# A change to a kernel

A Trainium2 kernel in raw Bass. Each change is traced through the code before it is run; then its result is given, and at the end why.

## The inputs

From the reference program:

~~~python
D_MODEL = 1024
BATCH = 1
SEQ = 512
DEPTH = 1
DN_HEADS = 4
DN_HEAD_DIM = 128
DN_WIDTH = DN_HEADS * DN_HEAD_DIM
CONV_WIDTH = 4
CHUNK = 64
SWA_HEADS = 8
SWA_KV_HEADS = 2
SWA_GROUP = SWA_HEADS // SWA_KV_HEADS
SWA_HEAD_DIM = 64
SWA_WIDTH = SWA_HEADS * SWA_HEAD_DIM
SWA_KV_WIDTH = SWA_KV_HEADS * SWA_HEAD_DIM
WINDOW = 128
MIX_WIDTH = DN_WIDTH + SWA_WIDTH
IN_SIZES = (3 * DN_WIDTH, DN_WIDTH, DN_HEADS, DN_HEADS, SWA_WIDTH, SWA_KV_WIDTH, SWA_KV_WIDTH)
IN_COLS = sum(IN_SIZES)
N_EXPERTS = 32
TOP_K = 4
D_FF = D_MODEL
SWIGLU_ALPHA = 1.702
SWIGLU_LIMIT = 7.0
MOE_BLOCK = 128
EPS = 1e-6
NEG = -1e30
DEPTH_2 = 2
N_MIXERS = 2
N_Q_HEADS = 8
N_KV_HEADS = 2
HEAD_DIM = D_MODEL // N_Q_HEADS
Q_PER_KV = N_Q_HEADS // N_KV_HEADS
ROT_DIM = HEAD_DIM // 4
ROPE_THETA = 500000.0
BLOCK = 128
D_RNN = 3 * D_MODEL // 2
N_RNN_BLOCKS = 16
RNN_BLOCK_W = D_RNN // N_RNN_BLOCKS
CONV_W = 4
CONV_LEFT = 2
LRU_C = 8.0
D_FF_2 = 4 * D_MODEL
DN_ALPHA = (2.0 * DEPTH_2) ** 0.25
def setup_inputs(seed=0):
    out = dict(first_inputs(seed))
    for name, value in second_inputs(seed + 1).items():
        if name != "x":
            out[name + "_2"] = value
    return out
def setup_inputs(seed=0):
    import zlib
    import numpy as np
    out = dict(_drawn_inputs(seed))
    spreads = {}
    factors = {'norm1_w': 4.923,
     'dn_norm_w': 6.085,
     'q_norm_w': 8.0,
     'k_norm_w': 8.0,
     'sinks': 102.767,
     'norm2_w': 3.078,
     'b_router': 3.99,
     'b_up': 8.0,
     'b_down': 48.4,
     'attn_sinks_2': 64.0,
     'rnn_conv_b_2': 3.176,
     'rnn_b_a_2': 59.2,
     'rnn_b_x_2': 23.728}
    for name, (base, spread) in spreads.items():
        noise = np.random.default_rng([zlib.crc32(name.encode()), seed]).standard_normal(out[name].shape)
        drawn = base * np.exp(spread * noise) if base else spread * noise
        out[name] = jnp.asarray(drawn.astype(out[name].dtype))
    for name, factor in factors.items():
        out[name] = (out[name] * factor).astype(out[name].dtype)
    return out
~~~

## The kernel

This version passes the check below. Parts that the changes do not touch are left out, as marked.

~~~python
from contextlib import ExitStack
import numpy as np
import concourse.bass as bass
from concourse import mybir
ALU = mybir.AluOpType
ACT = mybir.ActivationFunctionType
AX_X = mybir.AxisListType.X
F32 = mybir.dt.float32
BF16 = mybir.dt.bfloat16
I32 = mybir.dt.int32
U32 = mybir.dt.uint32
P = 128
T = 512
TT = T // P
D = 1024
KT = D // P
CH = 512
# ... lines 18 to 21 left out
SH, SG, SD = 8, 2, 64
# ... lines 23 to 30 left out
QH, KH, HD = 8, 2, 128
QK = QH // KH
ROT = HD // 4
RW, RB = 96, 16
LRU_C = 8.0
# ... lines 36 to 67 left out
def build(nc, A, out, dbg=None):
    ctx = ExitStack()
    sems = {}
    def S(name):
        if name not in sems:
            sems[name] = ctx.enter_context(nc.semaphore(name))
        return sems[name]
    with ctx:
# ... lines 76 to 80 left out
        X = sb("X", [P, TT, D])
        hT = sb("hT", [P, KT, T])
        slots = sb("slots", [P, 6, KT, CH])
        work = sb("work", [P, 13312])
        stage = sb("stage", [P, D])
        tmp = sb("tmp", [P, D])
# ... lines 87 to 89 left out
        ident = sb("ident", [P, P])
# ... lines 91 to 94 left out
        small = sb("small", [P, 256])
# ... lines 96 to 98 left out
        ps = ctx.enter_context(nc.psum_tensor("ps", [P, 8, CH], F32))
# ... lines 100 to 106 left out
        def load(sp, s, src, dst=None):
            sp.wait_ge(freed[s], loads[s] + 1)
            sp.dma_start(slots[:, s] if dst is None else dst, src).then_inc(landed[s], 16)
# ... lines 110 to 146 left out
        def ada_sp(sp):
            sp.dma_start(ada_bias, A["b_ada"]).then_inc(S("ada_bias_in"), 16)
            w = A["w_ada"][0]
            with sp.Fori(0, 2) as i:
                for s in range(6):
                    sp.wait_ge(freed[s], i + 1)
                    sp.dma_start(slots[:, s], wview(w[:, bass.ds(i * 6 * CH + s * CH, CH)])).then_inc(landed[s], 16)
            with sp.Fori(0, 4) as i:
                for s in range(6):
                    sp.wait_ge(freed[s], i + 3)
                    sp.dma_start(slots[:, s], wview(w2v[i, :, s * CH:(s + 1) * CH])).then_inc(landed[s], 16)
                sp.wait_ge(S("ada_bias2_used"), i + 1)
                sp.dma_start(ada_bias2, b2v[bass.ds(i, 1), :]).then_inc(S("ada_bias_in"), 16)
# ... lines 160 to 201 left out
        def ada_act(a):
# ... lines 203 to 206 left out
            with a.Fori(0, N_ADA // 2) as i:
                for b in range(2):
                    a.wait_ge(S("ada_acc_free"), i * 2 + b + 3)
                    a.wait_ge(S("ada_out"), i * 32 + b * 16 + 16)
                    a.copy(ada_row[:, b], ps[0:1, b]).then_inc(S("ada_row_free"), 1)
                    a.drain()
                    a.dma_start(mod_dram[:, bass.ds(i * 2 * CH + b * CH, CH)], ada_row[:, b]).then_inc(S("ada_out"), 16)
# ... lines 214 to 218 left out
        def mod_load(sp, key, scale_at, shift_at, gate_at, norm=None):
            for dst, at in ((modA, scale_at), (modB, shift_at), (modG, gate_at)):
                sp.dma_start(dst[:], mod_dram[0:1, at:at + D].broadcast_to([P, D])).then_inc(S("mod_in"), 16)
            if norm is not None:
                sp.dma_start(tmp[:], norm.broadcast_to([P, D])).then_inc(S("mod_in"), 16)
        def rms_scales_dve(v, key):
# ... lines 225 to 227 left out
            v.tensor_scalar(small[:, 4:8], small[:, 0:4], 1.0 / D, EPS, ALU.mult, ALU.add).then_inc(S("var"), 1)
# ... lines 229 to 231 left out
        def rms_scales_act(a, key):
            a.wait_ge(S("var"), before("var", key) + 1)
            a.activation(small[:, 8:12], small[:, 4:8], ACT.Sqrt).then_inc(S("sd"), 1)
        def norm_dve(v, key, rms, store=None):
# ... lines 236 to 241 left out
            with v.Fori(0, TT) as t:
# ... lines 243 to 250 left out
                v.tensor_tensor(stage[:], stage[:], modB[:], ALU.add).then_inc(S("stage_ready"), 1)
# ... lines 252 to 325 left out
        def proj_act(a):
            for j in range(12):
                a.wait_ge(S("conv_ready"), j + 1)
                a.activation(qkvT[:, j], stage[:, (j % 2) * CH:(j % 2 + 1) * CH], ACT.Silu).then_inc(S("conv_silu"), 1)
# ... lines 330 to 364 left out
        def dn1_pe(pe):
            for j in range(8):
# ... lines 367 to 369 left out
                pe.matmul(ps[:, j % 2], ones[:], stage[:, (j % 2) * CH:(j % 2 + 1) * CH], start=True, stop=True).then_inc(S("sq_sum"), 1)
# ... lines 371 to 385 left out
        def dn1_act(a):
            for j in range(8):
                if j >= 2:
                    a.wait_ge(S("sq_sum"), j - 1)
                a.activation(stage[:, (j % 2) * CH:(j % 2 + 1) * CH], qkvT[:, j], ACT.Square).then_inc(S("sq_ready"), 1)
# ... lines 391 to 397 left out
            a.activation(g_s[0:C, 32:64], g_s[0:C, 32:64], ACT.Ln, bias=1.0).then_inc(S("sp_ln"), 1)
            a.activation(beta, g_s[0:C, 64:96], ACT.Sigmoid).then_inc(S("beta_ready"), 1)
            a.wait_ge(S("gcum_product"), 2)
            a.copy(grow.rearrange("p (b s) c -> p b (s c)", b=4), ps[:, 0:4]).then_inc(S("grow_out"), 1)
            a.wait_ge(S("dec_diff"), 1)
            a.activation(dec, dec, ACT.Exp).then_inc(S("dec_exp"), 1)
            a.wait_ge(S("dec_diff"), 2)
            a.activation(dec, dec, ACT.Exp).then_inc(S("dec_exp"), 1)
# ... lines 406 to 410 left out
            a.activation(grow, grow, ACT.Exp).then_inc(S("exps"), 1)
        gab_abs = g_s[0:C, 32:64]
        def dn1_act_norm(a, j):
# ... lines 414 to 417 left out
            a.activation(tmp[:, (j % 2) * CH:(j % 2 + 1) * CH], ps[:, j % 2], ACT.Sqrt, scale=f, bias=epsc[:, 0:1] if j < 4 else epsc[:, 1:2]).then_inc(S("norm_used"), 1)
        def dn1_dve(v):
# ... lines 420 to 438 left out
            v.tensor_tensor(hn(g_s[0:C, 0:32]), hn(g_s[0:C, 0:32]), consts16[0:C, 8:12].unsqueeze(1).broadcast_to([C, NC, 4]), ALU.mult).then_inc(S("g_ready"), 1)
            v.drain()
            gm = tinvT
            v.tensor_tensor(gm, g_s[0:C, 0:32].unsqueeze(2).broadcast_to([C, NS, C]),
                            upper[0:C, 0:C].unsqueeze(1).broadcast_to([C, NS, C]), ALU.mult).then_inc(S("gmask_ready"), 1)
# ... lines 444 to 461 left out
            v.tensor_tensor(dec, grow[0:C], gc, ALU.subtract).then_inc(S("grow_used"), 1)
# ... lines 463 to 468 left out
            v.wait_ge(S("exps"), 1)
# ... lines 470 to 533 left out
        def dn2_dve(v):
# ... lines 535 to 537 left out
            for n in range(NC):
# ... lines 539 to 551 left out
                v.tensor_tensor(vnew, usb, ps[0:C, 4].rearrange("p (h d) -> p h d", h=DH), ALU.subtract).then_inc(S("v_new"), 1)
# ... lines 553 to 558 left out
        def dn2_act(a):
            for n in range(NC):
                a.wait_ge(S("o_ps"), n + 1)
                a.copy(otok[(n % 2) * C:(n % 2 + 1) * C, n // 2], ps[0:C, 5]).then_inc(S("o_out"), 1)
        def mixer_loads(sp):
# ... lines 564 to 566 left out
            sp.dma_start(sinks[:, 0:SH], A["sinks"].broadcast_to([P, SH])).then_inc(S("dnw_in"), 16)
            sp.dma_start(sinks[:, SH:2 * SH], A["attn_sinks_2"].broadcast_to([P, SH])).then_inc(S("dnw_in"), 16)
        dnw = sb("dnw", [P, DD])
        qnw = sb("qnw", [P, 2 * SD])
        sinks = sb("sinks", [P, 2 * SH])
# ... lines 572 to 589 left out
        def dn3_act(a):
            a.wait_ge(S("var"), before("var", "dn") + 1)
            a.activation(o_ss, o_ss, ACT.Sqrt).then_inc(S("sd"), 1)
        swb = scratch[:, 0:2048].rearrange("p (h n) -> p h n", h=SH)
        lg = scratch[:, 2048:4096].rearrange("p (h n) -> p h n", h=SH)
# ... lines 595 to 601 left out
        def sw_load(sp):
            sp.dma_start(swb, A["k_swbias"].rearrange("p (h n) -> p h n", h=SH)).then_inc(S("swb_in"), 16)
        def sw_dve(v):
# ... lines 605 to 608 left out
            with v.Fori(0, TT) as t:
# ... lines 610 to 612 left out
                v.tensor_reduce(small[:, 0:NH], sq.rearrange("p (h d) -> p h d", d=SD), AX_X, ALU.add)
                v.drain()
                v.tensor_scalar(small[:, 0:NH], small[:, 0:NH], 1.0 / SD, EPS, ALU.mult, ALU.add).then_inc(S("sw_ms"), 1)
                v.wait_ge(S("sw_rms"), t + 1)
                v.reciprocal(small[:, 0:NH], small[:, 0:NH])
                v.drain()
                qn = sqn[:, 0:512].rearrange("p (j g d) -> p g j d", j=SQ, g=SG)
                v.tensor_tensor(qn, swtok[:, t, 0:512].rearrange("p (g j d) -> p g j d", g=SG, j=SQ),
                                small[:, 0:SH].rearrange("p (g j) -> p g j", g=SG).unsqueeze(3).broadcast_to([P, SG, SQ, SD]), ALU.mult)
                kn = sqn[:, 512:640].rearrange("p (g d) -> p g d", g=SG)
                v.tensor_tensor(kn, swtok[:, t, 512:640].rearrange("p (g d) -> p g d", g=SG),
                                small[:, SH:NH].unsqueeze(2).broadcast_to([P, SG, SD]), ALU.mult)
                v.drain()
                q8 = sqn[:, 0:512].rearrange("p (h d) -> p h d", d=SD)
                v.tensor_tensor(q8, q8, qnw[:, 0:SD].unsqueeze(1).broadcast_to([P, SH, SD]), ALU.mult)
                v.tensor_tensor(kn, kn, qnw[:, SD:2 * SD].unsqueeze(1).broadcast_to([P, SG, SD]), ALU.mult)
# ... lines 629 to 634 left out
                v.tensor_copy(kTw[:, P:2 * P], ps[:, 5, 0:P]).then_inc(S("att_qk_ready"), 1)
                v.wait_ge(S("att_scores"), t + 1)
                v.scalar_tensor_tensor(lg.rearrange("p h n -> p (h n)"), ps[:, 0:4].rearrange("p b n -> p (b n)"), SD ** -0.5, swb.rearrange("p h n -> p (h n)"), ALU.mult, ALU.add)
                v.drain()
                v.tensor_scalar(lg[:, :, 0:P], lg[:, :, 0:P], edge[:, bass.ds(t, 1)], None, ALU.add)
                v.drain()
                v.tensor_reduce(small[:, 16:24], lg, AX_X, ALU.max)
# ... lines 642 to 653 stand in the diff
                v.drain()
                v.wait_ge(S("att_pv"), t + 1)
                v.tensor_tensor(mixed[:, t, CH:2 * CH].rearrange("p (h d) -> p h d", h=SH), ps[:, 4].rearrange("p (h d) -> p h d", h=SH),
                                small[:, 32:40].unsqueeze(2).broadcast_to([P, SH, SD]), ALU.mult).then_inc(S("att_tile_done"), 1)
        edge = sb("edge", [P, TT])
        def sw_act(a):
            with a.Fori(0, TT) as t:
# ... lines 661 to 667 stand in the diff
        def sw_pe(pe):
            pe.nop().then_inc(S("att_tile_done"), 1)
            with pe.Fori(0, TT) as t:
                pe.wait_ge(S("att_normed"), t + 1)
                for j in range(4):
                    pe.transpose(ps[:, 4, j * P:(j + 1) * P], sqn[:, j * P:(j + 1) * P], ident[:])
                pe.transpose(ps[:, 5, 0:P], sqn[:, 512:640], ident[:]).then_inc(S("att_turned"), 1)
                pe.wait_ge(S("att_qk_ready"), t + 1)
                for h in range(SH):
# ... lines 677 to 679 left out
                pe.wait_ge(S("att_exp"), t + 1)
                for j in range(16):
                    h, b = j // 2, j % 2
                    ins = pe.transpose(ps[:, j // 4, (j % 4) * P:(j % 4 + 1) * P], lg[:, h, b * P:(b + 1) * P], ident[:])
                ins.then_inc(S("att_pturned"), 1)
                pe.wait_ge(S("att_pT"), t + 1)
                for h in range(SH):
# ... lines 687 to 690 left out
                pe.wait_ge(S("att_tile_done"), t + 2)
# ... lines 692 to 695 left out
        def turn_tiles_dve(v, key, src):
            with v.Fori(0, TT) as t:
                v.wait_ge(S("stage_free"), t + 1 + before("stage_free", key))
                v.tensor_copy(stage[:], src[:, t]).then_inc(S("stage_ready"), 1)
        def pair_sp(sp, w, s0):
            for h in range(2):
                load(sp, s0 + h, wview(w[:, h * CH:(h + 1) * CH]))
        def pair_pe(pe, key, s0):
            for h in range(2):
# ... lines 705 to 710 left out
                pe.drain().then_inc(freed[s0 + h], 1)
        def pair_dve_residual(v, key):
            v.nop().then_inc(S("bank_free"), TT)
            for h in range(2):
                for t in range(TT):
                    v.wait_ge(S("product"), before("product", key) + h * TT + t + 1)
                    c = slice(h * CH, (h + 1) * CH)
                    v.tensor_tensor(stage[:, 0:CH], ps[:, t], modG[:, c], ALU.mult).then_inc(S("bank_free"), 1)
# ... lines 719 to 794 left out
        def route_dve(v):
# ... lines 796 to 804 left out
            v.tensor_scalar(small[:, 0:4], top[:, :, 0], -1.0, None, ALU.mult).then_inc(S("route_step"), 1)
# ... lines 806 to 810 left out
            v.tensor_reduce(mask, oneh.rearrange("p (t j) e -> p t e j", t=TT), AX_X, ALU.add).then_inc(S("route_step"), 1)
# ... lines 812 to 827 left out
            v.tensor_reduce(ov[0:E, 1:2], ov[0:E, 2:5], AX_X, ALU.add).then_inc(S("route_step"), 1)
# ... lines 829 to 862 left out
        def h2_pool(g, key):
            g.nop().then_inc(S("h2_tile"), 1)
            with g.Fori(0, TT) as t:
                g.wait_ge(S("stage_ready"), t + 1 + before("stage_ready", key))
                g.dma_start(h2_dram[bass.ds(t * P, P), :], stage[:]).then_inc(S("h2_out"), 16)
# ... lines 868 to 889 left out
        def moe_sp_first(sp):
            for s in range(6):
                sp.wait_ge(freed[s], loads[s] + 1)
                sp.dma_start(slots[:, s], moe_w(0, s)).then_inc(landed[s], 16)
        def moe_sp(sp):
            nb = blocks(sp)
            with sp.Fori(1, nb) as b:
                e = sp.value_load(tab[0:1, bass.ds(b, 1)], min_val=0, max_val=E - 1)
                for s in range(6):
                    sp.wait_ge(freed[s], b + (loads[s] + 1))
                    sp.dma_start(slots[:, s], moe_w(e, s)).then_inc(landed[s], 16)
# ... lines 901 to 904 left out
        def moe_gather(g, b, n):
            row = g.value_load(tab[0:1, bass.ds(b, 1)] if not isinstance(b, int) else tab[0:1, b:b + 1], min_val=0, max_val=LROWS - P)
            g.dma_start(idxA[:], list_dram[bass.ds(row, P), :]).then_inc(S("idxA_in"), 16)
# ... lines 908 to 910 left out
            g.indirect_dma_start(xg, None, h2_dram, bass.IndirectOffsetOnAxis(ap=idxA[:, 0:1], axis=0)).then_inc(S("xg_in"), 16)
            return row
        def moe_pool(g):
# ... lines 914 to 917 left out
            with g.Fori(0, nb) as b:
# ... lines 919 to 922 left out
                g.dma_start(idxB[:], list_dram[bass.ds(row, P), :]).then_inc(S("idxB_in"), 16)
# ... lines 924 to 980 left out
        def moe_act(a):
            a.nop().then_inc(S("moe_turned_out"), 2)
            for j in range(2):
                a.wait_ge(S("moe_turned"), j + 1)
                a.copy(xgT[:, 4 * j:4 * j + 4].rearrange("p k n -> p (k n)"), ps[:, 6 + j]).then_inc(S("moe_turned_out"), 1)
            nb = blocks(a)
            with a.Fori(0, nb) as b:
                def out(j, dst, half):
                    a.wait_ge(S("moe_turned"), b * 4 + (j + 3))
                    a.copy(dst[:, 4 * half:4 * half + 4].rearrange("p k n -> p (k n)"), ps[:, 6 + j % 2]).then_inc(S("moe_turned_out"), 1)
                def sig(h):
                    a.wait_ge(S("g_clipped"), b * 2 + (h + 1))
                    a.activation(sbuf_, gbuf, ACT.Sigmoid, scale=ALPHA).then_inc(S("sig_ready"), 1)
# ... lines 994 to 999 left out
        def moe_dve(v):
# ... lines 1001 to 1004 left out
            with v.Fori(0, nb) as b:
                v.tensor_copy(ohb[:], ohE[:, bass.ds(b, 1)].broadcast_to([96, P])).then_inc(S("ohb_ready"), 1)
# ... lines 1007 to 1043 left out
        def ln_loads(sp, key, i, s):
            sp.dma_start(tmp[:], A["ln_g_2"][i, s:s + 1].broadcast_to([P, D])).then_inc(S("ln_in"), 16)
# ... lines 1046 to 1072 left out
        def ln_act(a, key):
            a.wait_ge(S("var"), before("var", key) + 1)
            a.activation(small[:, 8:12], small[:, 4:8], ACT.Sqrt).then_inc(S("sd"), 1)
# ... lines 1076 to 1080 left out
        qtok = work[:, 0:6144].rearrange("p (t n) -> p t n", t=TT)
        kTa = work[:, 6144:7680].rearrange("p (g n) -> p g n", g=KH)
        qTb = work[:, 7680:8704].rearrange("p (h n) -> p h n", h=QH)
        glog = work[:, 8704:10240].rearrange("p (h n) -> p h n", h=QK)
        gpT = work[:, 10240:11776].rearrange("p (j n) -> p j n", j=12)
        gqb = work[:, 11776:13312].rearrange("p (t n) -> p t n", t=TT)
        rope = modA[:, 0:TT * ROT].rearrange("p (t b n) -> p t b n", t=TT, b=2)
        rt = tmp[:, 0:640].rearrange("p (b h n) -> p b h n", b=4, h=10)
        vpad = scratch[:, 4096:5632].rearrange("p (b n) -> p b n", b=6)
        def at_loads(sp):
            sp.dma_start(rope, A["k_rope"].rearrange("p (t b n) -> p t b n", t=TT, b=2)).then_inc(S("at_in"), 16)
            sp.dma_start(gqb, A["k_gqbias"].rearrange("p (t n) -> p t n", t=TT)).then_inc(S("at_in"), 16)
        def at_pe(pe):
            for s in range(3):
                take(pe, s)
                for t in range(TT):
                    pe.wait_ge(S("bank_free"), before("bank_free", "at") + s * TT + t + 1)
                    for k in range(KT):
                        ins = pe.matmul(ps[:, t], hT[:, k, t * P:(t + 1) * P], slots[:, s, k], start=k == 0, stop=k == KT - 1)
# ... lines 1100 to 1102 left out
            for g in range(KH):
                for t in range(TT):
                    ins = pe.transpose(ps[:, 4 + g, t * P:(t + 1) * P], qtok[:, t, QH * HD + g * HD:QH * HD + (g + 1) * HD], ident[:])
            ins.then_inc(S("k_turned"), 1)
            with pe.Fori(0, TT) as t:
                pe.wait_ge(S("att_normed"), t + (TT + 1))
                for h in range(QH):
                    ins = pe.transpose(ps[:, 6 + h // 4, (h % 4) * P:(h % 4 + 1) * P], stage[:, h * HD:(h + 1) * HD], ident[:])
# ... lines 1111 to 1129 stand in the diff
                for t in range(TT):
                    v.wait_ge(S("product"), before("product", "at") + s * TT + t + 1)
                    v.tensor_copy(qtok[:, t, s * CH:(s + 1) * CH], ps[:, t]).then_inc(S("bank_free"), 1)
            v.wait_ge(S("at_in"), 32)
            v.memset(kTa, 0.0)
            v.drain()
            H = ROT // 2
            for t in range(TT):
                q = qtok[:, t, 0:1280].rearrange("p (h d) -> p h d", d=HD)
# ... lines 1139 to 1146 left out
                v.tensor_tensor(q1, rt[:, 0], rt[:, 1], ALU.subtract)
# ... lines 1148 to 1151 left out
            v.tensor_copy(kTa[:, :, P:P + T], ps[:, 4:6])
            v.memset(vpad[:, 0], 0.0)
            v.memset(vpad[:, 5], 0.0)
            v.tensor_copy(vpad[:, 1:5], qtok[:, :, 1280:1536])
            v.drain()
# ... lines 1157 to 1194 stand in the diff
                for t in range(TT):
                    v.wait_ge(S("product"), before("product", key) + h * TT + t + 1)
                    v.tensor_copy(Y[:, t, h * CH:(h + 1) * CH], ps[:, t]).then_inc(S("bank_free"), 1)
        h1T = work[:, 0:4096].rearrange("p (m n) -> p m n", m=8)
        NB = 4
        def mlp_sp(sp, i):
            w1, w2 = A["mlp_w1_2"][i], A["mlp_w2_2"][i]
            with sp.Fori(0, NB) as b:
                for s in range(2):
                    sp.wait_ge(freed[s], b + (loads[s] + 1))
                    sp.dma_start(slots[:, s], wview(w1[:, bass.ds(b * 2 * CH + s * CH, CH)])).then_inc(landed[s], 16)
                for s in range(2):
                    sp.wait_ge(freed[2 + s], b + (loads[2 + s] + 1))
                    sp.dma_start(slots[:, 2 + s], wview(w2[bass.ds(b * D, D), s * CH:(s + 1) * CH])).then_inc(landed[2 + s], 16)
            for s in range(4):
                loads[s] += NB
        def mlp_pe(pe, key):
            with pe.Fori(0, NB) as b:
                for s in range(2):
                    pe.wait_ge(landed[s], b * 16 + (16 * uses[s] + 16))
                    for m in range(4):
                        pe.wait_ge(S("hid_free"), b * 8 + (s * 4 + m + 1) + before("hid_free", key))
                        for k in range(KT):
                            ins = pe.matmul(ps[:, m], slots[:, s, k, m * P:(m + 1) * P], hT[:, k, :], start=k == 0, stop=k == KT - 1)
# ... lines 1219 to 1221 left out
                for s in range(2):
                    pe.wait_ge(landed[2 + s], b * 16 + (16 * uses[2 + s] + 16))
                    for t in range(TT):
                        pe.wait_ge(S("out_free"), b * 8 + (s * 4 + t + 1) + before("out_free", key))
                        for k in range(KT):
                            ins = pe.matmul(ps[:, 4 + t], h1T[:, k, t * P:(t + 1) * P], slots[:, 2 + s, k], start=k == 0, stop=k == KT - 1)
# ... lines 1228 to 1231 left out
        def mlp_act(a, key):
            a.nop().then_inc(S("hid_free"), 4)
            with a.Fori(0, NB) as b:
                for j in range(8):
                    a.wait_ge(S("hid"), b * 8 + (j + 1) + before("hid", key))
                    a.wait_ge(S("relu_free"), b * 8 + (j + 1) + before("relu_free", key))
                    a.activation(stage[:, (j % 2) * CH:(j % 2 + 1) * CH], ps[:, j % 4], ACT.Relu).then_inc(S("hid_free"), 1)
# ... lines 1239 to 1257 left out
        xr = work[0:RW, 0:8192].rearrange("p (n t) -> p n t", n=RB)
        uu, aa = stage[0:RW, 0:CH], stage[0:RW, CH:2 * CH]
        rr, bb = tmp[0:RW, 0:CH], tmp[0:RW, CH:2 * CH]
        hf, hb = modA[0:RW, 0:CH], modA[0:RW, CH:2 * CH]
        wg = work[0:RW, 8192:8192 + 3072].rearrange("p (j n) -> p j n", n=RW)
        rp = modB[0:RW, 0:RB * 12]
        rcw = rp[:, 0:64].rearrange("p (w n) -> p w n", w=4)
        rcb = rp[:, 64:80]
        rba = rp[:, 80:112].rearrange("p (d n) -> p d n", d=2)
        rbx = rp[:, 112:144].rearrange("p (d n) -> p d n", d=2)
        lam = rp[:, 144:176].rearrange("p (d n) -> p d n", d=2)
        def bv(a):
            return a.rearrange("a (n p) -> p (a n)", p=RW)
        def rnn_small(sp):
# ... lines 1272 to 1274 left out
            for d in range(2):
                for dst, name in ((rba, "rnn_b_a_2"), (rbx, "rnn_b_x_2"), (lam, "rnn_lam_2")):
                    sp.dma_start(dst[:, d], bv(A[name][0, d:d + 1])).then_inc(S("rnn_in"), 16)
        def rnn_w_half(sp, h):
            W = A["rnn_w_in_2"][0]
# ... lines 1280 to 1288 stand in the diff
                sp.wait_ge(S("wg_free"), 1)
            for j, name in enumerate(("rnn_w_a_2", "rnn_w_x_2")):
                sp.dma_start(wg[:, j * RB:(j + 1) * RB], A[name][0, d].rearrange("n i j -> i n j")).then_inc(S("wg_in"), 16)
        NRIN = 11 * 16
        ysA = hT[0:RW].rearrange("p k t -> p (k t)").rearrange("p (n t) -> p n t", n=8)
        ysB = scratch[0:RW, 0:4096].rearrange("p (n t) -> p n t", n=8)
        def ys(n):
            return ysA[:, n] if n < 8 else ysB[:, n - 8]
        def rnn_pe(pe):
            for h in range(2):
                for s in range(4):
                    take(pe, s)
                    for m in range(4):
                        j = h * 16 + s * 4 + m
                        if j < RB + 4:
                            pe.wait_ge(S("bank_free"), before("bank_free", "r") + j + 1)
                        else:
                            pe.wait_ge(S("z_read"), TT + j - (RB + 4) + 1)
                        for k in range(KT):
                            ins = pe.matmul(ps[0:RW, m], slots[:, s, k, m * RW:(m + 1) * RW], hT[:, k, :], start=k == 0, stop=k == KT - 1)
                        ins.then_inc(S("product"), 1)
                    pe.drain().then_inc(freed[s], 1)
        def rnn_dve(v):
            v.wait_ge(S("rnn_in"), NRIN)
            v.nop().then_inc(S("bank_free"), 4)
            for n in range(RB):
                u, y = ps[0:RW, n % 4], xr[:, n]
# ... lines 1316 to 1323 left out
        gate_dram = dram("gate_dram", (RB, RW, T))
        gst = stage[0:RW].rearrange("p (b n) -> p b n", b=2)
        def rnn_act(a):
            for n in range(RB):
                a.wait_ge(S("product"), before("product", "r") + 16 + n + 1)
                if n >= 1:
                    a.wait_ge(S("gate_out"), n * 16)
                a.activation(gst[:, n % 2], ps[0:RW, n % 4], ACT.Gelu_apprx_tanh).then_inc(S("z_read"), 1)
# ... lines 1332 to 1394 stand in the diff
                if n >= 1:
                    sp.wait_ge(S("gate_back"), n * 16)
                if n >= 2:
                    sp.wait_ge(S("gated"), n - 1)
                sp.dma_start(gin[:, n % 2], gate_dram[n]).then_inc(S("gate_back"), 16)
        def rnn3_dve(v):
            for n in range(RB):
                v.wait_ge(S("gate_back"), n * 16 + 16)
                v.tensor_tensor(xr[:, n], ys(n), gin[:, n % 2], ALU.mult).then_inc(S("gated"), 1)
# ... lines 1404 to 1408 left out
        def rnn3_pe(pe):
            pe.wait_ge(S("gated"), RB)
            for h in range(2):
                s0 = (4, 0)[h]
                take(pe, s0)
                take(pe, s0 + 1)
                for t in range(TT):
                    pe.wait_ge(S("bank_free"), before("bank_free", "_ro") + h * TT + t + 1)
                    for n in range(RB):
                        ins = pe.matmul(ps[:, t], xr[:, n, t * P:(t + 1) * P], slots[0:RW, s0 + n // 8, n % 8], start=n == 0, stop=n == RB - 1)
                    ins.then_inc(S("product"), 1)
                pe.drain().then_inc(freed[s0], 1)
                pe.drain().then_inc(freed[s0 + 1], 1)
# ... lines 1422 to 1426 left out
        def reached(sp, n):
            sp.wait_ge(S("stage_done"), 4 * n)
# ... lines 1429 to 1432 left out
        with nc.Block() as block:
            @block.sync
            def _(sp):
# ... lines 1436 to 1439 left out
                reached(sp, 7)
                moe_sp_first(sp)
                reached(sp, 10)
# ... lines 1443 to 1445 left out
                    loads[s] = 0
                for s in range(3):
                    load(sp, s, wview(A["attn_w_in_2"][0][:, s * CH:(s + 1) * CH]))
                pair_sp(sp, A["attn_w_out_2"][0], 4)
# ... lines 1450 to 1457 stand in the diff
                reached(sp, 27)
                out_sp(sp)
            def first_slots():
                landed[:] = [S(f"landed{i}") for i in range(6)]
# ... lines 1462 to 1464 left out
                def end():
                    meet(pe, "pe")
# ... lines 1467 to 1506 left out
                def end():
                    meet(v, "dve")
# ... lines 1509 to 1542 left out
                def end():
                    meet(a, "act")
# ... lines 1545 to 1575 left out
            def _(g):
                def end():
                    meet(g, "pool")
# ... lines 1579 to 1591 left out
                at_loads(g); end()
                ln_loads(g, "a", 0, 0); end()
                end()
                mod_load(g, "4", *mods(0, 1)); end()
                ln_loads(g, "b", 0, 1); end()
# ... lines 1597 to 1603 stand in the diff
                ln_loads(g, "d", 1, 1); end()
                end()
_INS = ['x', 'c', 'w_ada', 'b_ada', 'norm1_w', 'w_in', 'conv_w', 'a_log', 'dt_bias', 'dn_norm_w', 'q_norm_w', 'k_norm_w',
        'sinks', 'w_out', 'norm2_w', 'w_router', 'b_router', 'w_up', 'b_up', 'w_down', 'b_down', 'c_2', 'ada_w_2',
        'ada_b_2', 'ln_g_2', 'ln_b_2', 'attn_w_in_2', 'attn_w_out_2', 'attn_sinks_2', 'rnn_w_in_2', 'rnn_conv_w_2',
# ... lines 1609 to 1611 left out
def kernel(**inputs):
# ... lines 1613 to 1618 left out
    given = {name: inputs[name] for name in _INS}
# ... lines 1620 to 1631 left out
~~~

## The check

Each version is built for the chip and then run in the instruction-level simulator with its race detector on. The run must end, and the outputs must be finite and agree with the reference within bounds. A version can fail by a data race, a semaphore race, a deadlock, NaN or inf, wrong values, a read of memory that it has not written, or a refusal by the build. The simulator fills memory that was never written with NaN and refuses most reads of bytes that still belong to an earlier tile.

## Change 1, to the kernel above

~~~diff
--- before.py
+++ after.py
@@ -642,12 +642,10 @@
                 v.drain()
                 v.tensor_tensor(small[:, 16:24], small[:, 16:24], sinks[:, 0:SH], ALU.max)
                 v.drain()
-                v.tensor_tensor(lg, lg, small[:, 16:24].unsqueeze(2).broadcast_to([P, SH, 2 * P]), ALU.subtract)
                 v.tensor_tensor(small[:, 24:32], sinks[:, 0:SH], small[:, 16:24], ALU.subtract)
+                v.tensor_scalar(small[:, 40:48], small[:, 16:24], -1.0, None, ALU.mult)
                 v.drain().then_inc(S("att_shifted"), 1)
                 v.wait_ge(S("att_exp"), t + 1)
-                v.tensor_reduce(small[:, 32:40], lg, AX_X, ALU.add)
-                v.drain()
                 v.tensor_tensor(small[:, 32:40], small[:, 32:40], small[:, 24:32], ALU.add)
                 v.drain()
                 v.reciprocal(small[:, 32:40], small[:, 32:40])
@@ -661,7 +659,8 @@
                 a.wait_ge(S("sw_ms"), t + 1)
                 a.activation(small[:, 0:NH], small[:, 0:NH], ACT.Sqrt).then_inc(S("sw_rms"), 1)
                 a.wait_ge(S("att_shifted"), t + 1)
-                a.activation(lg, lg, ACT.Exp)
+                for h in range(SH):
+                    a.activation(lg[:, h], lg[:, h], ACT.Exp, bias=small[:, 40 + h:41 + h], accum_out=small[:, 32 + h:33 + h])
                 a.activation(small[:, 24:32], small[:, 24:32], ACT.Exp).then_inc(S("att_exp"), 1)
                 a.wait_ge(S("att_pturned"), t + 1)
                 a.copy(pT.rearrange("p (b j) n -> p b (j n)", b=4), ps[:, 0:4]).then_inc(S("att_pT"), 1)
@@ -1111,19 +1110,24 @@
                 ins.then_inc(S("att_turned"), 1)
                 pe.wait_ge(S("att_qk_ready"), t + (TT + 1))
                 for g in range(KH):
+                    if g:
+                        pe.wait_ge(S("att_shifted"), t * 2 + (g + TT))
                     for j in range(QK):
                         ins = pe.matmul(ps[:, j, 0:3 * P], qTb[:, g * QK + j], kTa[:, g, bass.ds(t * P, 3 * P)], start=True, stop=True)
                     ins.then_inc(S("att_scores"), 1)
+                for g in range(KH):
                     pe.wait_ge(S("att_exp"), t * 2 + (g + 1 + TT))
                     for j in range(12):
-                        ins = pe.transpose(ps[:, j // 4, (j % 4) * P:(j % 4 + 1) * P], glog[:, j // 3, (j % 3) * P:(j % 3 + 1) * P], ident[:])
+                        ins = pe.transpose(ps[:, 4 + j // 4, (j % 4) * P:(j % 4 + 1) * P], glogs[g][:, j // 3, (j % 3) * P:(j % 3 + 1) * P], ident[:])
                     ins.then_inc(S("att_pturned"), 1)
                     pe.wait_ge(S("att_pT"), t * 2 + (g + 1 + TT))
+                    if g:
+                        pe.wait_ge(S("att_tile_done"), t * 2 + (g + 1 + TT))
                     for j in range(QK):
                         for b in range(3):
-                            ins = pe.matmul(ps[:, 4, j * P:(j + 1) * P], gpT[:, 3 * j + b], vpad[:, bass.ds(t + b, 1), g * HD:(g + 1) * HD], start=b == 0, stop=b == 2)
+                            ins = pe.matmul(ps[:, 7, j * P:(j + 1) * P], gpT[:, 3 * j + b], vpad[:, bass.ds(t + b, 1), g * HD:(g + 1) * HD], start=b == 0, stop=b == 2)
                     ins.then_inc(S("att_pv"), 1)
-                    pe.wait_ge(S("att_tile_done"), t * 2 + (g + 2 + TT))
+                pe.wait_ge(S("att_tile_done"), t * 2 + (3 + TT))
         def at_dve(v):
             v.nop().then_inc(S("bank_free"), 4)
             for s in range(3):
@@ -1157,38 +1161,47 @@
             with v.Fori(0, TT) as t:
                 v.tensor_copy(stage[:], qtok[:, t, 0:D]).then_inc(S("att_normed"), 1)
                 v.wait_ge(S("att_turned"), t + (TT + 1))
-                v.tensor_copy(qTb.rearrange("p (b h) n -> p b (h n)", b=2), ps[:, 6:8])
-                v.drain().then_inc(S("att_qk_ready"), 1)
+                v.tensor_copy(qTb.rearrange("p (b h) n -> p b (h n)", b=2), ps[:, 6:8]).then_inc(S("att_qk_ready"), 1)
                 for g in range(KH):
+                    mx, sk, nm = (small[:, 16 * g + 4 * j:16 * g + 4 * j + 4] for j in (0, 1, 3))
+                    snk = sinks[:, SH + g * QK:SH + (g + 1) * QK]
                     v.wait_ge(S("att_scores"), t * 2 + (g + 1 + TT))
-                    v.scalar_tensor_tensor(glog, ps[:, 0:4, 0:3 * P], HD ** -0.5, gqb[:, bass.ds(t, 1)].broadcast_to([P, QK, 3 * P]), ALU.mult, ALU.add)
+                    v.scalar_tensor_tensor(glogs[g], ps[:, 0:4, 0:3 * P], HD ** -0.5, gqb[:, bass.ds(t, 1)].broadcast_to([P, QK, 3 * P]), ALU.mult, ALU.add)
                     v.drain()
-                    v.tensor_reduce(small[:, 0:4], glog, AX_X, ALU.max)
+                    v.tensor_reduce(mx, glogs[g], AX_X, ALU.max)
                     v.drain()
-                    v.tensor_tensor(small[:, 0:4], small[:, 0:4], sinks[:, SH + g * QK:SH + (g + 1) * QK], ALU.max)
+                    v.tensor_tensor(mx, mx, snk, ALU.max)
                     v.drain()
-                    v.tensor_tensor(glog, glog, small[:, 0:4].unsqueeze(2).broadcast_to([P, QK, 3 * P]), ALU.subtract)
-                    v.tensor_tensor(small[:, 4:8], sinks[:, SH + g * QK:SH + (g + 1) * QK], small[:, 0:4], ALU.subtract)
+                    v.tensor_tensor(sk, snk, mx, ALU.subtract)
+                    v.tensor_scalar(nm, mx, -1.0, None, ALU.mult)
                     v.drain().then_inc(S("att_shifted"), 1)
+                for g in range(KH):
+                    sk, sm = (small[:, 16 * g + 4 * j:16 * g + 4 * j + 4] for j in (1, 2))
                     v.wait_ge(S("att_exp"), t * 2 + (g + 1 + TT))
-                    v.tensor_reduce(small[:, 8:12], glog, AX_X, ALU.add)
+                    v.tensor_tensor(sm, sm, sk, ALU.add)
                     v.drain()
-                    v.tensor_tensor(small[:, 8:12], small[:, 8:12], small[:, 4:8], ALU.add)
-                    v.drain()
-                    v.reciprocal(small[:, 8:12], small[:, 8:12])
+                    v.reciprocal(sm, sm)
                     v.drain()
                     v.wait_ge(S("att_pv"), t * 2 + (g + 1 + TT))
-                    v.tensor_tensor(qtok[:, t, g * CH:(g + 1) * CH].rearrange("p (h d) -> p h d", h=QK), ps[:, 4].rearrange("p (h d) -> p h d", h=QK),
-                                    small[:, 8:12].unsqueeze(2).broadcast_to([P, QK, HD]), ALU.mult).then_inc(S("att_tile_done"), 1)
-                    v.drain()
+                    v.tensor_tensor(qtok[:, t, g * CH:(g + 1) * CH].rearrange("p (h d) -> p h d", h=QK), ps[:, 7].rearrange("p (h d) -> p h d", h=QK),
+                                    sm.unsqueeze(2).broadcast_to([P, QK, HD]), ALU.mult).then_inc(S("att_tile_done"), 1)
+                v.drain()
+        glogs = [glog, hT[:].rearrange("p k t -> p (k t)")[:, 0:3 * CH].rearrange("p (h n) -> p h n", h=QK)]
         def at_act(a):
             with a.Fori(0, TT) as t:
-                for g in range(KH):
+                def exps(g):
                     a.wait_ge(S("att_shifted"), t * 2 + (g + 1 + TT))
-                    a.activation(glog, glog, ACT.Exp)
-                    a.activation(small[:, 4:8], small[:, 4:8], ACT.Exp).then_inc(S("att_exp"), 1)
+                    for j in range(QK):
+                        a.activation(glogs[g][:, j], glogs[g][:, j], ACT.Exp, bias=small[:, 16 * g + 12 + j:16 * g + 13 + j],
+                                     accum_out=small[:, 16 * g + 8 + j:16 * g + 9 + j])
+                    a.activation(small[:, 16 * g + 4:16 * g + 8], small[:, 16 * g + 4:16 * g + 8], ACT.Exp).then_inc(S("att_exp"), 1)
+                def probs_out(g):
                     a.wait_ge(S("att_pturned"), t * 2 + (g + 1 + TT))
-                    a.copy(gpT.rearrange("p (b j) n -> p b (j n)", b=3), ps[:, 0:3]).then_inc(S("att_pT"), 1)
+                    a.copy(gpT.rearrange("p (b j) n -> p b (j n)", b=3), ps[:, 4:7]).then_inc(S("att_pT"), 1)
+                exps(0)
+                exps(1)
+                probs_out(0)
+                probs_out(1)
         def pair_dve_store(v, key):
             v.nop().then_inc(S("bank_free"), TT)
             for h in range(2):
@@ -1280,9 +1293,11 @@
             for s in range(4):
                 c = h * RW * RB + s * 4 * RW
                 load(sp, s, wview(W[:, c:c + 4 * RW]), slots[:, s, :, 0:4 * RW])
-        def rnn_w_out(sp, h, s0):
+        def rnn_w_out(sp, h, s0, reach=None):
             WO = A["rnn_w_out_2"][0].rearrange("(n p) c -> p n c", p=RW)
             for q in range(2):
+                if q and reach:
+                    reached(sp, reach)
                 load(sp, s0 + q, WO[:, q * 8:(q + 1) * 8, h * CH:(h + 1) * CH], slots[0:RW, s0 + q])
         def rnn_gate_loads(sp, d):
             if d:
@@ -1332,63 +1347,108 @@
                 a.drain()
                 a.dma_start(gate_dram[n], gst[:, n % 2]).then_inc(S("gate_out"), 16)
             a.wait_ge(S("gate_out"), RB * 16)
+        BB = 4
+        NBAT = 2 * RB // BB
+        def four(a):
+            return a[0:RW].rearrange("p (m t) -> p m t", m=BB)
+        flat = [slots[:, i].rearrange("p k n -> p (k n)") for i in range(6)]
+        decays = [four(flat[0][:, 0:2048]), four(flat[1][:, 0:2048]), four(flat[5][:, 0:2048])]
+        inputs = [four(flat[0][:, 2048:4096]), four(flat[1][:, 2048:4096]), four(flat[5][:, 2048:4096])]
+        mults = [four(flat[3][:, 0:2048]), four(flat[3][:, 2048:4096]), four(work[:, 11264:13312])]
+        squares = [stage[0:RW, 0:CH], stage[0:RW, CH:2 * CH], tmp[0:RW, 0:CH], tmp[0:RW, CH:2 * CH]]
         def rnn2_pe(pe):
-            for d in range(2):
-                pe.wait_ge(S("wg_in"), (d + 1) * 32)
-                for n in range(RB):
-                    j = d * RB + n
-                    if j:
-                        pe.wait_ge(S("gate_read"), j)
-                    pe.matmul(ps[0:RW, 0], wg[:, n], xr[:, n], start=True, stop=True)
-                    pe.matmul(ps[0:RW, 1], wg[:, RB + n], xr[:, n], start=True, stop=True).then_inc(S("gate_ps"), 1)
-                pe.drain().then_inc(S("wg_free"), 1)
+            for k in range(NBAT):
+                d, n0 = k * BB // RB, k * BB % RB
+                if n0 == 0:
+                    pe.wait_ge(S("wg_in"), (d + 1) * 32)
+                for m in range(BB):
+                    if k:
+                        pe.wait_ge(S("gate_read"), (k - 1) * BB + m + 1)
+                    pe.matmul(ps[0:RW, m], wg[:, n0 + m], xr[:, n0 + m], start=True, stop=True)
+                    pe.matmul(ps[0:RW, BB + m], wg[:, RB + n0 + m], xr[:, n0 + m], start=True, stop=True).then_inc(S("gate_ps"), 1)
+                if n0 == RB - BB:
+                    pe.drain().then_inc(S("wg_free"), 1)
         def rnn2_act(a):
             a.wait_ge(S("lam_abs"), 1)
             a.activation(lexp, lexp, ACT.Exp, scale=-1.0)
             a.drain()
             a.activation(lexp, lexp, ACT.Ln, bias=1.0).then_inc(S("lam_ln"), 1)
-            for j in range(2 * RB):
-                d, n = j // RB, j % RB
-                a.wait_ge(S("gate_ps"), j + 1)
-                if j:
-                    a.wait_ge(S("scan_done"), j)
-                a.activation(rr, ps[0:RW, 0], ACT.Sigmoid, bias=rba[:, d, n:n + 1])
-                a.activation(uu, ps[0:RW, 1], ACT.Sigmoid, bias=rbx[:, d, n:n + 1]).then_inc(S("gate_read"), 1)
-                a.wait_ge(S("log_a"), j + 1)
-                a.activation(aa, rr, ACT.Exp)
-                a.activation(bb, rr, ACT.Tanh, scale=-1.0).then_inc(S("exp_tanh"), 1)
-                a.wait_ge(S("one_m"), j + 1)
-                a.activation(bb, bb, ACT.Sqrt).then_inc(S("mult_ready"), 1)
+            a.wait_ge(S("lam_abs"), 2)
+            def front(k):
+                d, n0 = k * BB // RB, k * BB % RB
+                A_, U_, M_ = decays[k % 3], inputs[k % 3], mults[k % 3]
+                if k >= 3:
+                    a.wait_ge(S("scan_done"), k - 2)
+                for m in range(BB):
+                    n = n0 + m
+                    a.wait_ge(S("gate_ps"), k * BB + m + 1)
+                    a.activation(A_[:, m], ps[0:RW, m], ACT.Sigmoid, bias=rba[:, d, n:n + 1])
+                    a.activation(U_[:, m], ps[0:RW, BB + m], ACT.Sigmoid, bias=rbx[:, d, n:n + 1]).then_inc(S("gate_read"), 1)
+                a.drain()
+                for m in range(BB):
+                    n = n0 + m
+                    a.activation(M_[:, m], A_[:, m], ACT.Tanh, scale=lamn[:, d, n:n + 1])
+                a.drain()
+                for m in range(BB):
+                    n = n0 + m
+                    a.activation(A_[:, m], A_[:, m], ACT.Exp, scale=lam[:, d, n:n + 1]).then_inc(S("exp_tanh"), 1)
+            for k in range(NBAT + 1):
+                if k < NBAT:
+                    front(k)
+                if k:
+                    a.wait_ge(S("one_m"), k)
+                    a.activation(mults[(k - 1) % 3], mults[(k - 1) % 3], ACT.Sqrt).then_inc(S("mult_ready"), 1)
         lexp = hf[:, 0:32].rearrange("p (d n) -> p d n", d=2)
+        lneg = hb[:, 0:32].rearrange("p (d n) -> p d n", d=2)
+        lamn = rp[:, 0:32].rearrange("p (d n) -> p d n", d=2)
+        def rnn2_pool(g):
+            rnn_gate_loads(g, 1)
+            for k in range(NBAT):
+                for m in range(BB):
+                    g.wait_ge(S("exp_tanh"), k * BB + m + 1)
+                    if k:
+                        g.wait_ge(S("one_m"), k)
+                    a_ = decays[k % 3][:, m]
+                    g.tensor_tensor(squares[m], a_, a_, ALU.mult).then_inc(S("log_a"), 1)
         def rnn2_dve(v):
-            v.tensor_scalar(hb[:, 0:32].rearrange("p (d n) -> p d n", d=2), lam, -1.0, None, ALU.mult)
-            v.drain()
-            v.tensor_tensor(lexp, hb[:, 0:32].rearrange("p (d n) -> p d n", d=2), lam, ALU.max).then_inc(S("lam_abs"), 1)
+            v.tensor_scalar(lneg, lam, -1.0, None, ALU.mult)
+            v.drain()
+            v.tensor_tensor(lexp, lneg, lam, ALU.max).then_inc(S("lam_abs"), 1)
             v.wait_ge(S("lam_ln"), 1)
-            v.scalar_tensor_tensor(lam, hb[:, 0:32].rearrange("p (d n) -> p d n", d=2), 0.0, lexp, ALU.max, ALU.add)
-            v.drain()
-            v.tensor_scalar(lam, lam, -LRU_C, None, ALU.mult)
-            v.drain()
-            for j in range(2 * RB):
-                d, n = j // RB, j % RB
-                v.wait_ge(S("gate_read"), j + 1)
-                v.tensor_scalar(rr, rr, lam[:, d, n:n + 1], None, ALU.mult).then_inc(S("log_a"), 1)
-                v.tensor_tensor(uu, uu, xr[:, n], ALU.mult)
-                v.wait_ge(S("exp_tanh"), j + 1)
-                v.tensor_tensor(hb, aa, aa, ALU.mult)
-                v.drain()
-                v.scalar_tensor_tensor(bb, hb, 1.0, bb, ALU.add, ALU.mult).then_inc(S("one_m"), 1)
-                v.wait_ge(S("mult_ready"), j + 1)
-                v.tensor_tensor(uu, uu, bb, ALU.mult)
-                v.drain()
-                if d == 0:
-                    v.tensor_tensor_scan(ys(n), aa, uu, 0.0, ALU.mult, ALU.add).then_inc(S("scan_done"), 1)
+            v.scalar_tensor_tensor(lam, lneg, 0.0, lexp, ALU.max, ALU.add)
+            v.drain()
+            v.tensor_scalar(lamn, lam, LRU_C, None, ALU.mult)
+            v.drain()
+            v.tensor_scalar(lam, lamn, -1.0, None, ALU.mult).then_inc(S("lam_abs"), 1)
+            def ends(k):
+                d, n0 = k * BB // RB, k * BB % RB
+                A_, U_, M_ = decays[k % 3], inputs[k % 3], mults[k % 3]
+                v.wait_ge(S("mult_ready"), k + 1)
+                v.tensor_tensor(U_, U_, M_, ALU.mult)
+                v.drain()
+                for m in range(BB):
+                    if d == 0:
+                        ins = v.tensor_tensor_scan(ys(n0 + m), A_[:, m], U_[:, m], 0.0, ALU.mult, ALU.add)
+                    else:
+                        ins = v.tensor_tensor_scan(M_[:, m, ::-1], A_[:, m, ::-1], U_[:, m, ::-1], 0.0, ALU.mult, ALU.add)
+                v.drain()
+                if d:
+                    y4 = (ysA if n0 < 8 else ysB)[:, n0 % 8:n0 % 8 + BB]
+                    v.tensor_tensor(y4, y4, M_, ALU.add)
                     v.drain()
-                else:
-                    v.tensor_tensor_scan(hf[:, ::-1], aa[:, ::-1], uu[:, ::-1], 0.0, ALU.mult, ALU.add).then_inc(S("scan_done"), 1)
-                    v.drain()
-                    v.tensor_tensor(ys(n), ys(n), hf, ALU.add)
-                    v.drain()
+                v.drain().then_inc(S("scan_done"), 1)
+            for k in range(NBAT + 1):
+                if k < NBAT:
+                    n0 = k * BB % RB
+                    A_, U_, M_ = decays[k % 3], inputs[k % 3], mults[k % 3]
+                    v.wait_ge(S("gate_read"), (k + 1) * BB)
+                    v.tensor_tensor(U_, U_, xr[:, n0:n0 + BB], ALU.mult)
+                    for m in range(BB):
+                        v.wait_ge(S("log_a"), k * BB + m + 1)
+                        v.scalar_tensor_tensor(M_[:, m], squares[m], 1.0, M_[:, m], ALU.add, ALU.mult)
+                    v.drain().then_inc(S("one_m"), 1)
+                if k:
+                    ends(k - 1)
         gin = stage[0:RW].rearrange("p (b n) -> p b n", b=2)
         def rnn3_loads(sp):
             for n in range(RB):
@@ -1450,8 +1510,8 @@
                 reached(sp, 14)
                 mlp_sp(sp, 0)
                 rnn_w_half(sp, 0)
-                rnn_w_out(sp, 0, 4)
                 rnn_w_half(sp, 1)
+                rnn_w_out(sp, 0, 4, reach=22)
                 rnn_w_out(sp, 1, 0)
                 reached(sp, 23)
                 mlp_sp(sp, 1)
@@ -1597,7 +1657,7 @@
                 end()
                 mod_load(g, "5", *mods(1, 0)); end()
                 rnn_small(g); rnn_gate_loads(g, 0); end()
-                rnn_gate_loads(g, 1); end()
+                rnn2_pool(g); end()
                 rnn3_loads(g); ln_loads(g, "c", 1, 0); end()
                 end()
                 mod_load(g, "6", *mods(1, 1)); end()
~~~

### Trace

1. Hunks in order.
 - sw_dve/sw_act: the subtraction from `lg` and the sum reduction go. `small[:, 40:48]` holds the negated max; eight activations use it as bias and put sums in `small[:, 32:40]`.
 - at_pe: both groups' scores come first (banks 0-3), probability transposes move to banks 4-6, PV moves to bank 7.
 - at_dve/at_act: two logit buffers `glogs`, the second in `hT`; `small` split into 16 columns per group; ACT order becomes exps 0, exps 1, probs 0, probs 1.
 - rnn_w_out: `reach` delays the second slot.
 - rnn2: batches of four, 8 PSUM banks, buffers in slots 0, 1, 3, 5 and `work[:, 11264:13312]`; squares move to the Pool engine.
 - SP order: half 1 loads before w_out, with `reach=22`.
 - Pool list: `rnn_gate_loads(g, 1)` becomes `rnn2_pool(g)`.

2. sw: is the bias written before ACT reads it? `v.tensor_scalar(small[:, 40:48], ...)` precedes `v.drain().then_inc(S("att_shifted"), 1)`, and ACT waits for t+1. The sums precede the activation that carries `att_exp`. The Trainium skill's page on TensorE lists ACT as strict FIFO, so that increment follows them. The next tile's sums overwrite columns 32:40 only after the next `att_shifted`, behind DVE's last read of them. Closed.

3. at, semaphore values at t=0, with sw having left `att_shifted` at 4 and `att_tile_done` at 5 (one nop plus four). PE for g=1 waits `att_shifted` >= 0+1+4 = 5, the first group's shift, so DVE has read banks 0-3. PV for g=1 waits `att_tile_done` >= 6, group 0's evacuation of bank 7. The tile ends on 7. At t=3 the last wait is 6+3+4 = 13 = 5+8. Counts agree.

4. at, banks. Could the transposes into banks 4-6 meet the qTb copy of banks 6:8? `att_qk_ready` now sits on that copy, and PE waits for it before the scores. Group 1's transposes follow the `att_pT` wait for group 0, so ACT has left banks 4-6. The next tile's query transposes into 6 and 7 follow the `att_pT` wait and `att_tile_done` 7. In bank 7 each j finishes b=0..2 before the next start, so a cleared bit hurts no open group. Closed.

5. at, order of work: DVE does both shifts before waiting on `att_exp`; ACT does both exps before waiting on `att_pturned`; PE does both score groups first. No cycle appears. `gpT` is rewritten for g=1 only after `att_pturned`, which sits behind group 0's PV matmuls; the TensorE page says matmuls complete in program order. `glogs[1]` covers `hT` columns 0:1536; the projections that read `hT` precede `att_scores` on PE. Columns 0:16 and 16:32 of `small` do not overlap. Closed.

6. rnn buffers. `xr` takes work 0:8192, `wg` 8192:11264, the third mult buffer 11264:13312, so they are disjoint. Slots 0, 1 and 3 were consumed in the projection stage. Slot 5 is withheld until `reached(sp, 22)`. The printed tail of the pool list has 14 ends from `at_loads`; if 27 is the last, rnn2's end is the 22nd. The meet code is left out, so this count is consistent rather than proved. Slot 4, loaded early, holds no rnn2 buffer.

7. rnn2 PE, by hand. RB=16, BB=4, NBAT=8. k=0: `wg_in` 32, four pairs into banks m and 4+m. k=1 waits `gate_read` 1..4, k=2 waits 5..8, k=3 waits 9..12. Only at `n0 == RB - BB` (k=3, n0=12) comes `pe.drain().then_inc(S("wg_free"), 1)`; the second is at k=7.

8. rnn2 ACT, by hand. k=0: `front(0)` brings `gate_read` to 4 and `exp_tanh` to 4. k=1: `front(1)` brings `gate_read` to 8 and `exp_tanh` to 8; then `a.wait_ge(S("one_m"), k)` with k=1. `front(2)`, which would bring `gate_read` to 9..12, stands behind this wait on ACT's stream.

9. rnn2 DVE, by hand. k=0: waits `gate_read` 4, multiplies `U_`, then `v.wait_ge(S("log_a"), k * BB + m + 1)`, that is 1. The only `.then_inc(S("one_m"), 1)` follows four of these waits. So ACT's `one_m` 1 needs `log_a` 4.

10. rnn2 Pool. `log_a` is now raised only by `g.tensor_tensor(squares[m], a_, a_, ALU.mult)`. Its stream begins with `rnn_gate_loads(g, 1)`, and that begins, for d=1, with `sp.wait_ge(S("wg_free"), 1)`, where `sp` is the Pool engine. Is that met before the squares are needed? It needs PE to finish batch 3. Batch 3 needs `gate_read` 9, which `front(2)` gives; `front(2)` needs `one_m` 1; `one_m` needs `log_a` 4; `log_a` needs Pool past its first wait. The ring closes on itself.

11. Could something break the ring? The two `wg_free` increments come at k=3 and k=7, both later than needed, and `rnn_pe` as printed raises none. The three-deep buffers do not help: the `scan_done` wait starts only at k=3, while ACT halts at k=1. In the old code Pool did nothing but load in this stage, so waiting at the head of its stream was harmless; the squares now queue behind it. No timing changes this, since each engine's stream is in order.

12. Other rnn2 points, briefly. `lamn` shares columns 0:32 with the conv weights, which the earlier stage used. The second `lam_abs` is on DVE's last scaling, before ACT reads `lam` or `lamn`. `squares[m]` for the next batch wait on `one_m`, which follows DVE's drain.

13. Weighing: attention and the sliding window close. The stage number 22 is not fully shown but is consistent. The ring Pool → `wg_free` → PE batch 3 → `gate_read` 9 → ACT `front(2)` → `one_m` 1 → DVE → `log_a` → Pool is certain on every schedule, with `gate_read` stopped at 8 and `log_a` at 0. The forecast is a hang in the recurrent stage.

Verdict before the run: it deadlocks (chance of passing: 3 in 100).

### Result

The version deadlocked.

~~~text
DeadlockException: Deadlock detected!
simulate(): machine quiescent with 51 timeline(s) still parked — deadlock:
  core 0 I-2530: parked on SemWait { wait: SyncWait { sync_type: semaphore, id: 195, ant_name: Some("gate_read"), wait_mode: sem_ge_imm, wait_value: Some(9), wait_reg: None }, receive_overhead_ns: 29 }
  core 0 I-333: parked on SemWait { wait: SyncWait { sync_type: semaphore, id: 129, ant_name: Some("stage_done"), wait_mode: sem_ge_imm, wait_value: Some(88), wait_reg: None }, receive_overhead_ns: 0 }
  core 0 I-4805: parked on SemWait { wait: SyncWait { sync_type: semaphore, id: 234, ant_name: Some("log_a"), wait_mode: sem_ge_imm, wait_value: Some(1), wait_reg: None }, receive_overhead_ns: 7 }
[cut]
~~~

## Trying a fix

Step 10 found it. `gate_read` 9 is PE's batch 3, `log_a` 1 DVE's first batch, `stage_done` 88 SP's `reached(sp, 22)`; the rest is cut. `rnn_gate_loads(g, 1)` must follow the squares of batches 0 to 3 and precede batch 4.

~~~diff
--- before.py
+++ after.py
@@ -1403,6 +1403,7 @@
         lamn = rp[:, 0:32].rearrange("p (d n) -> p d n", d=2)
         def rnn2_pool(g):
-            rnn_gate_loads(g, 1)
             for k in range(NBAT):
+                if k == NBAT // 2:
+                    rnn_gate_loads(g, 1)
                 for m in range(BB):
                     g.wait_ge(S("exp_tanh"), k * BB + m + 1)
~~~

Squares of batch 3 need `exp_tanh` 16, hence `gate_ps` 16, so `wg_free` 1 needs nothing more from Pool when it reaches k=4. PE's batch 4 then gets `wg_in` 64, and `wg` is overwritten only after PE's drain. The remaining risk is a fault hidden behind the hang: the scans, the reused slots, or the left-out meet code behind stage 22. The traced counts agree, so a pass is likely. Chance of passing: 83 in 100.

The patched version passed the check.

The pass confirms that the ring is broken; no chip ran the patched version. The patch cures the fault and keeps Pool's squares, but the load now waits behind three more batches than the ring requires. "must follow the squares of batches 0 to 3" is false: batch 0's squares suffice, since `one_m` 1 releases `front(2)` and with it `wg_free`. Preceding batch 4 is necessary.

## Why change 1 failed

An engine's stream is in order, so a wait in it holds back every increment behind it; if that same wait needs one of those increments, directly or through other engines, it is never met, on any schedule. The waits and the increments of the ring are all in the printed code. Before the change Pool only loaded in this stage, and `log_a` came from DVE, so the early wait for `wg_free` blocked nobody. On a chip the same waits are unsatisfiable, which the Trainium skill's page on debugging hangs gives as a cause of hangs; not run.

The trace in hindsight. The forecast was right, by the real cause. Step 10 decided it, built on the counts of steps 7 to 9. Step 6 rested on the left-out meet code for stage 22; the hang came with SP still in that wait, and the patched version's pass does not contradict the stage number. Step 12 rested on left-out lines for the earlier use of the conv weights. The attention closures of steps 2 to 5 fit the simulator pass of the patched version, whose patch does not touch them; that settles nothing about a chip.

To carry over. When an engine is given work that others wait on, check whether a wait ahead of that work in its stream needs progress which the work must enable; walk the semaphore counts batch by batch.
